# A change to a kernel

A Trainium2 kernel in Tile for eight cores. Each change is traced through the code before it is run; then its result is given, and at the end why.

## The inputs

From the reference program:

~~~python
D_MODEL = 1024
BATCH = 1
SEQ = 512
DEPTH = 2
N_MIXERS = 2
N_SUB = 3
D_FF = 2816
MLSTM_HEADS = 8
MLSTM_DQK = D_MODEL // (2 * MLSTM_HEADS)
MLSTM_DV = D_MODEL // MLSTM_HEADS
MLSTM_CHUNK = 64
CONV_WIDTH = 4
MLSTM_QK_COLS = 2 * MLSTM_HEADS * MLSTM_DQK
MLSTM_V_COLS = MLSTM_HEADS * MLSTM_DV
MLSTM_PROJ = MLSTM_QK_COLS + 2 * MLSTM_V_COLS + 2 * MLSTM_HEADS
DIL_GROUPS = ((128, 1), (512, 4), (2048, 16))
N_GROUPS = len(DIL_GROUPS)
ATTN_HEADS = 8
ATTN_HEAD_DIM = D_MODEL // ATTN_HEADS
ATTN_PROJ = N_GROUPS * 3 * ATTN_HEADS * ATTN_HEAD_DIM
ALPHA = (2 * DEPTH) ** 0.25
BETA = (8 * DEPTH) ** -0.25
LN_EPS = 1e-5
RMS_EPS = 1e-6
N_MLSTM_LAYERS = (DEPTH + 1) // 2
N_ATTN_LAYERS = DEPTH // 2
kernel_name = 'hybrid_mlstm_dilated_attn_macaron_deepnorm_adaln'
~~~

The reference program's inputs, by name, type and shape, before any split over the cores:

~~~text
x: bfloat16 [1, 512, 1024]
c: bfloat16 [1, 1024]
ada_w: bfloat16 [2, 1024, 9216]
ada_b: bfloat16 [2, 9216]
ln_g: bfloat16 [2, 3, 1024]
ln_b: bfloat16 [2, 3, 1024]
ffn_w_in: bfloat16 [2, 2, 1024, 5632]
ffn_w_out: bfloat16 [2, 2, 2816, 1024]
mlstm_w_in: bfloat16 [1, 1024, 3088]
mlstm_gate_bias: bfloat16 [1, 16]
mlstm_conv_w: bfloat16 [1, 4, 1024]
mlstm_head_gain: bfloat16 [1, 1024]
mlstm_w_out: bfloat16 [1, 1024, 1024]
attn_w_in: bfloat16 [1, 1024, 9216]
attn_w_out: bfloat16 [1, 1024, 1024]
~~~

## The kernel

This version passes the check below. Parts that the changes do not touch are left out, as marked.

~~~python
import ml_dtypes
import numpy as np
from concourse import bass, mybir
F32 = mybir.dt.float32
BF = mybir.dt.bfloat16
I32 = mybir.dt.int32
OP = mybir.AluOpType
AF = mybir.ActivationFunctionType
AX = mybir.AxisListType
ALPHA = 4.0 ** 0.25
LN_EPS = 1e-5
RMS_EPS = 1e-6
NEG = -1.0e30
LOG1P = (0.99999893, -0.49988376, 0.33125863, -0.23573773, 0.1505704, -0.06759748, 0.01453925)
RSQ = (1.87641343, -1.2517366, 0.37532364)
RSA, RSB = RSQ[1] / RSQ[2], RSQ[0] / RSQ[2]
CORES = ("core_a", "core_b", "hbm")
def input_shard_spec():
    return {
        "c": (None, CORES),
        "ada_w": (None, CORES, None),
        "ffn_w_out": (None, None, CORES, None),
        "mlstm_w_out": (None, CORES, None),
        "attn_w_out": (None, CORES, None),
        "mlstm_head_gain": (None, CORES),
    }
def _consts():
    p = np.arange(128)[:, None]
    f = np.arange(128)[None, :]
    ident = (p == f).astype(np.float32)
    utri = (p <= f).astype(np.float32)
    m0 = np.concatenate([np.where(f >= p, 0, NEG), np.where(f <= p, 0, NEG)], 1)
# ... lines 33 to 37 left out
    cmask = np.where(p <= f, 0, 1.0e30).astype(np.float32)
    return ident, utri, cmask, np.concatenate([m0] + ms, 1).astype(ml_dtypes.bfloat16)
WINDOW = 0.0
class Emit:
    HOP = 0.15
    def __init__(self, limits):
        self.free = dict(P=0.0, V=0.0, S=0.0, G=0.0)
        self.limits = {k: [0.0] * v for k, v in limits.items()}
        self.parked = []
        self.tasks = []
        self.n = 0
        self.now = 0.0
        self.tset = None
    def spawn(self, gen, ready, prio):
        self.n += 1
        self._step([gen, ready, prio, self.n, None], first=True)
    def event(self):
        return {"t": None}
    def done(self):
        return {"t": self.now}
    def fire(self, ev, dt=0.0):
        ev["t"] = self.now + dt
    def release(self, tag):
        self.limits[tag].append(self.now)
    def _step(self, task, first=False):
        try:
            task[4] = next(task[0]) if first else task[0].send(self.now)
        except StopIteration:
            return
        self.tasks.append(task)
    def switch(self, req):
        return 1.28 if req[0][1:] and req[0] != self.tset else 0.0
# ... lines 70 to 107 left out
JIT = [[0, 0, 0, 0], [0, 0, 0, 0], [0, 0, 0, 0], [0, 0, 0, 0], [-1, 0, 0, 0], [0, 0, 0, 0]]
BY_PE = [[0, 0, 0, 0], [1, 1, 1, 1], [0, 0, 0, 0], [0, 0, 0, 0], [1, 0, 1, 1], [0, 0, 0, 1]]
ZA = [1, 1, 1, 1, 0, 1, 1, 1, 1, 1, 1, 1, 1, 1, 1, 1, 1, 0, 1, 0, 1, 1, 1, 0]
PK, PC = 6, 0.5
OFF = dict(f=16, m=-8, a=-8, p=-4)
def kernel(tc, ins, outs):
    nc = tc.nc
    V, S, G, T = nc.vector, nc.scalar, nc.gpsimd, nc.tensor
    out = outs[0]
    GRP = [list(range(8))]
# ... lines 118 to 124 left out
    with tc.sbuf_pool(name="wp", bufs=1) as wp, tc.sbuf_pool(name="sb", bufs=1) as sb, tc.psum_pool(name="ps", bufs=1) as ps:
        depth = [8]
        issued = []
        def dma(**kw):
            ins_ = nc.sync.dma_start(**kw).ins
            if depth[0] < 8 and len(issued) >= depth[0]:
                tc.add_manual_dep(ins_, issued[-depth[0]].name,
                                  mybir.DependencyInfo(mybir.DependencyClass.Sync, mybir.DependencyReason.DATA), reason="load pacing")
            issued.append(ins_)
        dma2 = nc.scalar.dma_start
        def psA():
            return ps.tile([128, 2, 128], F32, name="pA", tag="pA", bufs=3)
        def psB():
            return ps.tile([128, 4, 128], F32, name="pB", tag="pB", bufs=2)
        def psC():
            return ps.tile([128, 512], F32, name="pC", tag="pX", bufs=3)
        def psS():
            return ps.tile([128, 512], F32, name="pC", tag="pX", bufs=3)
        ccr = wp.tile([128, 1], BF, name="ccr")
        dma(out=ccr[:], in_=ins["c"][0, :].rearrange("(p o) -> p o", o=1), allow_slow_non_contiguous=True)
        ident = wp.tile([128, 128], BF, name="ident")
        adat = {}
        def load_ada(k):
            l, s = divmod(k, 3)
            adat[k] = wp.tile([128, 24, 128], BF, name=f"ada{k}", tag="ada", bufs=2)
            n = 3 if k == 0 else 4
            w = 24 // n
            for h in range(n):
                def piece(h=h, load=dma2 if k == 0 and h < 2 else dma):
                    load(out=adat[k][:, w * h:w * h + w, :],
                         in_=ins["ada_w"][l, :, 3072 * s + 128 * w * h:3072 * s + 128 * w * (h + 1)].rearrange("p (j f) -> p j f", j=w))
                if k == 0 and h == 2:
                    return piece
                piece()
        x_sb = wp.tile([64, 1024], BF, name="x_sb")
        ada0_gate = load_ada(0)
        dma2(out=ident[:], in_=c_idb[:, :])
        pid = nc.sync.partition_id()
        dma(out=x_sb[:], in_=ins["x"][0].rearrange("(c q) d -> c q d", c=4)[:, bass.ds(pid * 16, 16), :])
        prow = wp.tile([96, 128], BF, name="prow")
        grow = wp.tile([5, 128], BF, name="grow")
        arow = wp.tile([72, 2, 128], BF, name="arow")
        dma2(out=arow[:], in_=ins["ada_b"].rearrange("l (j f) -> j l f", f=128))
        wi, wo = {}, {}
        def load_ffn(i):
            l, s = divmod(i, 2)
            wi[i] = wp.tile([128, 8, 2, 352], BF, name=f"wi{i}", tag="wi", bufs=2)
            wo[i] = wp.tile([128, 3, 1024], BF, name=f"wo{i}", tag="wo", bufs=2)
# ... lines 173 to 182 left out
            for m in range(3):
                M = 128 if m < 2 else 96
                dma(out=wo[i][0:M, m, :], in_=w2[128 * m:128 * m + M, :])
        wm = wp.tile([128, 8, 386], BF, name="wm")
        wmo = wp.tile([128, 1024], BF, name="wmo")
        brow = wp.tile([1, 2], BF, name="brow")
        wa = wp.tile([128, 8, 9, 128], BF, name="wa")
        wao = wp.tile([128, 1024], BF, name="wao")
        utri = wp.tile([128, 128], F32, name="utri")
        nutri = wp.tile([128, 128], F32, name="nutri")
        cmask = wp.tile([128, 128], F32, name="cmask")
        identf = wp.tile([128, 128], F32, name="identf")
        maskf = wp.tile([128, 1280], BF, name="maskf")
        def load_mlstm():
            src = ins["mlstm_w_in"][0].rearrange("(k p) f -> p k f", p=128)
            dma(out=grow[4:5, :], in_=ins["mlstm_head_gain"][:, :])
            dma(out=grow[0:4, 0:64], in_=ins["mlstm_conv_w"][0, :, bass.ds(pid * 64, 64)])
            dma(out=grow[0:4, 64:128], in_=ins["mlstm_conv_w"][0, :, bass.ds(pid * 64 + 512, 64)])
            dma(out=wm[:, :, 0:64], in_=src[:, :, bass.ds(pid * 64, 64)])
            dma(out=wm[:, :, 64:128], in_=src[:, :, bass.ds(pid * 64 + 512, 64)])
            for h in range(2):
                for o in range(2):
                    dma(out=wm[:, 4 * h:4 * h + 4, 128 + 128 * o:256 + 128 * o],
                        in_=src[:, 4 * h:4 * h + 4, bass.ds(pid * 128 + 1024 * (o + 1), 128)])
            for t in range(2):
                dma(out=wm[:, :, 384 + t:385 + t], in_=src[:, :, bass.ds(pid + 3072 + 8 * t, 1)], allow_slow_non_contiguous=True)
                dma(out=brow[:, t:t + 1], in_=ins["mlstm_gate_bias"][:, bass.ds(pid + 8 * t, 1)])
            dma(out=identf[:], in_=c_id[:, :])
            dma(out=utri[:], in_=c_ut[:, :])
            dma(out=nutri[:], in_=c_nut[:, :])
            dma(out=cmask[:], in_=c_cm[:, :])
            dma(out=wmo[:], in_=ins["mlstm_w_out"][0])
        def load_attn():
            src = ins["attn_w_in"][0].rearrange("(k p) (j f) -> p k j f", p=128, f=1024)
            for k in range(8):
                for j in range(0, 9, 3):
                    dma(out=wa[:, k, j:j + 3, :], in_=src[:, k, j:j + 3, bass.ds(pid * 128, 128)])
            dma(out=wao[:], in_=ins["attn_w_out"][0])
            dma(out=maskf[:], in_=c_mk[:, :])
        onesl = wp.tile([128, 128], BF, name="onesl")
        onesb = wp.tile([128, 128], BF, name="onesb")
        onesf = wp.tile([128, 128], F32, name="onesf")
        zrow = wp.tile([128, 128], F32, name="zrow")
        qkp = wp.tile([128, 3 + 512], BF, name="qkp")
        kT = wp.tile([128, 3, 512], BF, name="kT")
        vR = wp.tile([128, 4, 3, 128], BF, name="vR")
        mqk = wp.tile([64, 4, 2, 128], BF, name="mqk")
        mvR = wp.tile([128, 4, 129], BF, name="mvR")
        gcol = wp.tile([128, 4], F32, name="gcol")
        V.memset(onesb[:], 1.0)
        V.memset(onesl[:], 1.0 / 1024.0)
        V.memset(onesf[:], 1.0)
        ghalf = wp.tile([128, 1], F32, name="ghalf")
        lneps = wp.tile([128, 1], F32, name="lneps")
        V.memset(lneps[:], float(np.log(RMS_EPS)))
        mhalf = wp.tile([128, 1], F32, name="mhalf")
        V.memset(mhalf[:], -0.5)
        V.memset(zrow[:], 0.0)
        V.memset(qkp[:, 0:3], 0.0)
        V.memset(mvR[:, :, 128:129], 1.0)
        pcol = wp.tile([128, 96], F32, name="pcol")
        acol = wp.tile([128, 144], F32, name="acol")
        palpha = wp.tile([128, 96], F32, name="palpha")
        xT = wp.tile([128, 8, 4, 16], F32, name="xT")
        cond = wp.tile([128, 1], BF, name="cond")
        cdiag = wp.tile([128, 4, 128], BF, name="cdiag")
        def lng(k):
            return pcol[:, 8 * k:8 * k + 8]
        def lnb(k):
            return pcol[:, 48 + 8 * k:56 + 8 * k]
        arecv = [wp.tile([128, 8, 24 if k else 16], F32, name=f"arecv{k}") for k in range(6)]
        grecv = wp.tile([128, 8, 8], F32, name="grecv")
        rsb = [[wp.tile([128, 8, 8, 16], BF, name=f"rs{i}_{c}") for c in range(4)] for i in range(2)]
        agb = [[wp.tile([128, 8, 8, 16], BF, name=f"ag{i}_{c}") for c in range(4)] for i in range(2)]
        orecv = [agb[0][c][:].rearrange("p R g r -> p R (g r)") for c in range(4)]
        xr = [[wp.tile([128, 8, 16], F32, name=f"xr{i}_{c}") for c in range(4)] for i in range(2)]
        shared = [t[:] for t in arecv + [grecv] + rsb[0] + rsb[1] + agb[0] + agb[1]]
        def bc(ap):
            return ap.unsqueeze(2).to_broadcast([128, 8, 16])
        def bs(ap):
            return ap.unsqueeze(1).to_broadcast([128, 8, 16])
        mods = {}
        mst = {}
        EM = Emit(dict(pA=3, pB=2, pX=3, op=1, snd=3, post=3, ffn=2, cell=3, att=2))
        ev_h = {(k, c): EM.event() for k in range(6) for c in range(4)}
        ev_m = [EM.event() for _ in range(6)]
        ev_par, ev_m0 = EM.event(), EM.event()
        ev_in = {(k, c): EM.event() for k in range(6) for c in range(4)}
        for k in (1, 4):
            ev_in[(k, -1)] = EM.event()
            ev_in[(k, -1)]["t"] = 0.0
        ev_conv, ev_k, ev_v, ev_v4 = ([EM.event() for _ in range(4)] for _ in range(4))
        ev_ak = {(c, g): EM.event() for c in range(4) for g in range(3)}
        def exch():
            return 2.4 if 18 < EM.now < 90 else 1.9
        AO = 20
        def PR(k, c, ty):
            return PK * k + PC * c + OFF[ty] + JIT[k][c]
        ENG = mybir.EngineType
        with tc.collective(replica_groups=GRP, shared_outs=shared, sems=59) as cc, \
                tc.manual_schedule(engines={ENG.PE, ENG.Activation, ENG.DVE, ENG.Pool, ENG.SP}):
            nxt = iter(list(cc.sems))
            depth[0] = 4
            load_ffn(0)
            ada0_gate()
            depth[0] = 4
            load_ada(1)
            load_mlstm()
            depth[0] = 2
            load_ada(2)
            load_ffn(1)
            load_ada(3)
            load_ffn(2)
            depth[0] = 3
            load_ada(4)
            load_attn()
            load_ada(5)
            load_ffn(3)
            def bcast(dst, src, acq, **kw):
                sem = next(nxt)
                inc = cc.remote_dma_broadcast_einops(dst, src, remote_sem=sem, **kw)
                cc.wait_inc(sem, inc, acquire=[acq])
            def t_start():
                yield ("Ss", 0.2)
                warm = wp.tile([128, 1], F32, name="warm")
                S.activation(warm[:], onesf[:, 0:1], AF.Silu)
                yield ("S", 0.2)
                S.activation(cond[:], ccr[:], AF.Silu)
                EM.spawn(t_ada(0, 0, 16, None, t_mod0), 3.6, -5)
                EM.spawn(t_ada(0, 16, 24, grecv, t_gate0), 17.5, -2)
                dma2(out=prow[0:48, :], in_=ins["ln_g"].rearrange("l s (g f) -> (l s g) f", f=128))
                dma2(out=prow[48:96, :], in_=ins["ln_b"].rearrange("l s (g f) -> (l s g) f", f=128))
            def t_warm():
                yield ("acq", "pB")
                yield ("P", 3.5)
                pw = psB()
                for _ in range(33):
                    T.matmul(pw[:, 0, :], lhsT=onesb[:], rhs=onesl[:], start=True, stop=True)
                EM.release("pB")
            def t_x():
                yield ("acq", "pX")
                yield ("P", 0.5)
                px = psC()
                for g in range(8):
                    T.matmul(px[:, 64 * g:64 * g + 64], lhsT=x_sb[:, 128 * g:128 * g + 128], rhs=ident[0:64, 0:64], start=True, stop=True)
                yield ("S", 0.5)
                S.activation(xT[:].rearrange("p g c r -> p (g c r)"), px[:], AF.Copy)
                EM.release("pX")
                for c in range(4):
                    EM.spawn(t_h0(c), EM.now, c)
            def t_bias():
                yield ("acq", "pX")
                yield ("P", 0.2)
                pp = psC()
                for l in range(2):
                    T.matmul(pp[:, 72 * l:72 * l + 72], lhsT=arow[:, l, :], rhs=ident[0:72, 0:72], start=True, stop=True)
                yield ("V", 0.25)
                V.tensor_copy(acol[:], pp[:, 0:144])
                EM.release("pX")
                yield ("V", 0.13)
                sc = acol[:].rearrange("p (k f) -> p k f", k=6)[:, :, 8:16]
                V.tensor_scalar(sc, sc, 1.0, None, op0=OP.add)
                EM.fire(ev_par)
            def t_param():
                yield ("acq", "pX")
                yield ("P", 0.2)
                pp = psC()
                T.matmul(pp[:, 0:96], lhsT=prow[:], rhs=ident[0:96, 0:96], start=True, stop=True)
                yield ("V", 0.12)
                V.tensor_scalar(pcol[:, 0:48], pp[:, 0:48], RSQ[2], None, op0=OP.mult)
                yield ("V", 0.12)
                V.tensor_copy(pcol[:, 48:96], pp[:, 48:96])
                EM.release("pX")
                yield ("V", 0.12)
                V.tensor_scalar(palpha[:], pcol[:, 0:96], ALPHA, None, op0=OP.mult)
            def t_conv():
                yield ("acq", "pX")
                yield ("P", 0.3)
                pp = psC()
                T.matmul(pp[:, 0:5], lhsT=grow[:], rhs=ident[0:5, 0:5], start=True, stop=True)
                yield ("V", 0.2)
                ccol = wp.tile([128, 5], F32, name="ccol")
                V.tensor_copy(ccol[:], pp[:, 0:5])
                EM.release("pX")
                for j in range(4):
                    yield ("G", 0.34)
                    G.tensor_scalar(cdiag[:, j, :], ident[:], ccol[:, j:j + 1], 0.0, op0=OP.mult, op1=OP.add)
                yield ("G", 0.25)
                G.tensor_scalar(ghalf[:], ccol[:, 4:5], 0.5, 0.0, op0=OP.mult, op1=OP.add)
            def t_ada(k, j0=0, j1=24, recv=None, then=None):
                recv = arecv[k] if recv is None else recv
                yield ("acq", "pX")
                yield ("P", 0.03 * (j1 - j0))
                pa = psS()
                for j in range(j0, j1):
                    T.matmul(pa[:, j:j + 1], lhsT=adat[k][:, j, :], rhs=cond[:], start=True, stop=True)
                yield ("V", 0.1)
                asb = sb.tile([128, 24], F32, name="asb", tag="asb", bufs=2)
                V.tensor_copy(asb[:, 0:j1 - j0], pa[:, j0:j1])
                EM.release("pX")
                yield ("G", 0.15)
                bcast(recv[:], asb[:, 0:j1 - j0], recv[:], repeat="R p f -> S p R f")
                EM.spawn((then or t_mod)(k), EM.now + exch(), PR(k, 0, "p") - AO)
            def t_mod0(k):
                yield ("wait", ev_par)
                m = wp.tile([128, 16], F32, name="mod0")
                yield ("V", 0.22)
                V.tensor_reduce(m[:], arecv[0][:].rearrange("p r f -> p f r"), axis=AX.X, op=OP.add)
                yield ("V", 0.1)
                V.tensor_tensor(m[:], m[:], acol[:, 0:16], op=OP.add)
                mods[0] = [m[:, 8:16], m[:, 0:8], None]
                EM.fire(ev_m0)
            def t_gate0(k):
                yield ("wait", ev_m0)
                gt = wp.tile([128, 8], F32, name="gt0")
                yield ("V", 0.15)
                V.tensor_reduce(gt[:], grecv[:].rearrange("p r f -> p f r"), axis=AX.X, op=OP.add)
                yield ("V", 0.1)
                V.tensor_tensor(gt[:], gt[:], acol[:, 16:24], op=OP.add)
                yield ("V", 0.1)
                V.tensor_scalar(gt[:], gt[:], 0.5, 0.5, op0=OP.mult, op1=OP.add)
                mods[0][2] = gt[:]
                EM.fire(ev_m[0])
            def t_mod(k):
                yield ("wait", ev_par)
                m = wp.tile([128, 24], F32, name=f"mod{k}")
                rv = arecv[k]
                for n, d in ((4, 0.33), (2, 0.26), (1, 0.22)):
                    yield ("G", d)
# ... lines 412 to 414 left out
                A = wp.tile([128, 8], F32, name=f"A{k}")
                Bt = wp.tile([128, 8], F32, name=f"B{k}")
                gt = wp.tile([128, 8], F32, name=f"gt{k}")
# ... lines 418 to 428 left out
            def send_h(k, c, h):
                dst = agb[k % 2][c]
                bcast(dst[:].rearrange("p R g r -> p R (g r)"), h[:], dst[:], repeat="R p f -> S p R f")
                EM.fire(ev_h[(k, c)], exch())
                EM.spawn({1: t_mlstm, 4: t_attn}.get(k, t_ffn)(*((k, c) if k not in (1, 4) else (c,))), EM.now, PR(k, c, {1: "m", 4: "a"}.get(k, "f")))
            def t_h0(c):
                yield ("wait", ev_m0)
                A, B, _ = mods[0]
                h1 = sb.tile([128, 8, 16], F32, name="h1", tag="h1", bufs=3)
                yield ("V", 0.21)
                V.tensor_tensor(h1[:], xT[:, :, c, :], bc(A), op=OP.mult)
                h = sb.tile([128, 128], BF, name="h", tag="h", bufs=3)
# ... lines 441 to 446 left out
            def t_out(k, c, wts, acts, evs):
# ... lines 448 to 453 left out
                snd = sb.tile([128, 8, 8, 16], BF, name="snd", tag="snd", bufs=3)
                done = []
                def evac(hf, pb, ev):
                    yield ("S", 0.5)
                    S.activation(snd[:, :, 4 * hf:4 * hf + 4, :].rearrange("p d g r -> p g d r"),
                                 pb[:].rearrange("p g (d r) -> p g d r", d=8), AF.Copy)
                    EM.release("pB")
                    EM.fire(ev)
# ... lines 462 to 475 left out
                yield ("G", 0.15)
                dst = rsb[k % 2][c]
                bcast(dst[:].rearrange("p R g r -> p R (g r)"), snd[:].rearrange("p d g r -> p d (g r)"), dst[:], rearrange="R p S f -> S p R f")
                EM.release("snd")
                EM.spawn(t_post(k, c), EM.now + exch(), PR(k, c, "p"))
            def t_ffn(k, c):
                i = (k // 3) * 2 + (1 if k % 3 == 2 else 0)
                yield ("wait", ev_h[(k, c)])
                yield ("acq", "ffn")
                hT = agb[k % 2][c]
                acts = [None] * 3
                evs = []
                def act(m, M, pa, ev):
                    yield ("Ss", 0.22)
                    sg = sb.tile([128, 128], F32, name="sg", tag="sg", bufs=4)
                    S.activation(sg[0:M, :], pa[0:M, 0, :], AF.Silu)
                    yield ("V", 0.22)
                    a = sb.tile([128, 128], BF, name="act", tag="act", bufs=6)
                    V.tensor_tensor(a[0:M, :], sg[0:M, :], pa[0:M, 1, :], op=OP.mult)
                    acts[m] = a[0:M, :]
                    EM.release("pA")
                    EM.fire(ev)
                evs += [EM.event() for _ in range(3)]
                EM.spawn(t_out(k, c, [wo[i][0:128, 0, :], wo[i][0:128, 1, :], wo[i][0:96, 2, :]], acts, evs), EM.now, PR(k, c, "f"))
                for m in range(3):
                    M = 128 if m < 2 else 96
# ... lines 502 to 509 left out
            def t_mlstm(c):
                k = 1
                yield ("wait", ev_h[(k, c)])
                yield ("acq", "cell")
                hT = agb[1][c][:].rearrange("p R g r -> p (R g r)")
                yield ("acq", "pX")
                yield ("P", 0.57)
                pv = psC()
                for kk in range(8):
                    T.matmul(pv[:, 256:258], lhsT=hT[:, kk::8], rhs=wm[:, kk, 384:386], start=kk == 0, stop=False)
                T.matmul(pv[:, 256:258], lhsT=onesb[0:1, :], rhs=brow[:], start=False, stop=True)
                ev_g, ev_q, ev_so, ev_i, ev_gt = (EM.event() for _ in range(5))
                R = {}
                def vo():
# ... lines 524 to 526 left out
                    yield ("S", 0.2)
                    S.activation(mvR[:, c, 0:128], pv[:, 0:128], AF.Copy)
                    yield ("S", 0.2)
                    so = sb.tile([128, 128], F32, name="so", tag="so", bufs=3)
# ... lines 531 to 540 left out
                def qk():
                    yield ("acq", "pA")
                    yield ("P", 0.55)
                    pa = ps.tile([128, 4, 128], F32, name="pA", tag="pA", bufs=3)
                    for kk in range(8):
                        T.matmul(pa[:, 0, :], lhsT=wm[:, kk, 0:128], rhs=hT[:, kk::8], start=kk == 0, stop=kk == 7)
                    yield ("S", 0.2)
                    S.activation(qkp[:, 3 + 128 * c:131 + 128 * c], pa[:, 0, :], AF.Copy)
                    if c:
                        yield ("wait", ev_conv[c - 1])
# ... lines 551 to 556 left out
                    th = sb.tile([64, 2, 128], F32, name="cth", tag="cth", bufs=1)
# ... lines 558 to 565 left out
                gt = sb.tile([128, 2], F32, name="gates", tag="gates", bufs=4)
                EM.spawn(qk(), EM.now, PR(k, c, "m"))
                EM.spawn(vo(), EM.now, PR(k, c, "m"))
                def irow():
                    yield ("G", 0.26)
                    li = sb.tile([128, 128], F32, name="li", tag="li", bufs=2)
                    G.tensor_scalar(li[:], onesf[:], gt[:, 0:1], 0.0, op0=OP.mult, op1=OP.add)
                    R["li"] = li
                    EM.fire(ev_i)
                sm = sb.tile([128, 12], F32, name="gsm", tag="gsm", bufs=4)
# ... lines 576 to 585 left out
                S.activation(e, sm[:, 0:1], AF.Exp, scale=-1.0)
                EM.spawn(irow(), EM.now - 0.4, PR(k, c, "m"))
                yield ("V", 0.07, 0)
                V.tensor_tensor(e2, e, e, op=OP.mult)
                yield ("V", 0.07, 0)
                V.tensor_scalar(pd_, e, -c5, -c4, op0=OP.mult, op1=OP.add)
                yield ("V", 0.07, 0)
                V.tensor_scalar(pb_, e, -c3, -c2, op0=OP.mult, op1=OP.add)
                yield ("V", 0.07, 0)
                V.scalar_tensor_tensor(pd_, e2, -c6, pd_, op0=OP.mult, op1=OP.add)
                yield ("V", 0.07, 0)
                V.tensor_scalar(pa_, e, -c1, -c0, op0=OP.mult, op1=OP.add)
                yield ("V", 0.07)
                V.tensor_scalar(mf, f, 0.0, None, op0=OP.min)
                yield ("V", 0.07)
                V.tensor_scalar(pd_, pd_, e2, pb_, op0=OP.mult, op1=OP.add)
                yield ("V", 0.07)
                V.tensor_scalar(pd_, pd_, e2, pa_, op0=OP.mult, op1=OP.add)
                yield ("V", 0.07)
                V.tensor_scalar(lf, pd_, e, mf, op0=OP.mult, op1=OP.add)
                yield ("S", 0.29)
                lfr = sb.tile([128, 128], F32, name="lfr", tag="lfr", bufs=2)
                S.activation(lfr[:], onesf[:], AF.Copy, scale=lf)
                yield ("wait", ev_i)
                yield ("acq", "pX")
                yield ("P", 0.9)
                pf = psC()
                T.matmul(pf[:, 0:128], lhsT=R["li"][:], rhs=identf[:], start=True, stop=False)
                T.matmul(pf[:, 0:128], lhsT=lfr[:], rhs=nutri[:], start=False, stop=True)
                T.matmul(pf[:, 128:129], lhsT=utri[:], rhs=lf, start=True, stop=True)
                T.matmul(pf[:, 129:130], lhsT=onesf[:], rhs=lf, start=True, stop=True)
                yield ("wait", ev_in[(k, c - 1)])
                Mr = sb.tile([128, 128], F32, name="Mr", tag="Mr", bufs=3)
                Cn = wp.tile([128, 2], F32, name=f"carry{c}")
                col = sb.tile([128, 8], F32, name="mcol", tag="mcol", bufs=4)
                if c == 0:
                    Cp, Mp = zrow[:, 0:1], zrow[:, 0:1]
                else:
                    Cp = mst["C"]
                    yield ("V", 0.07)
                    V.tensor_tensor(col[:, 0:1], mst["M"], Cp, op=OP.add)
                    Mp = col[:, 0:1]
                yield ("V", 0.07, 0)
                V.tensor_tensor(sm[:, 6:7], gt[:, 0:1], pf[:, 128:129], op=OP.subtract)
                yield ("V", 0.38)
                V.tensor_tensor_scan(Mr[:], pf[:, 0:128], zrow[:], Mp, op0=OP.max, op1=OP.add)
                yield ("V", 0.08, 0)
                V.tensor_tensor(Cn[:, 0:1], pf[:, 129:130], Cp, op=OP.add)
                yield ("V", 0.08, 0)
                V.tensor_tensor(Cn[:, 1:2], Mr[:, 127:128], Cp, op=OP.subtract)
                mst["C"], mst["M"] = Cn[:, 0:1], Cn[:, 1:2]
                yield ("V", 0.25)
                D0 = sb.tile([128, 128], F32, name="D", tag="D", bufs=5)
                V.scalar_tensor_tensor(D0[:], Mr[:], sm[:, 6:7], cmask[:], op0=OP.subtract, op1=OP.max)
                EM.fire(ev_in[(k, c)])
                if c:
                    yield ("G", 0.25)
                    bias = sb.tile([128, 4], F32, name="mbias", tag="mbias", bufs=4)
                    G.tensor_scalar(bias[:, 0:c], gcol[:, 0:c], Cp, 0.0, op0=OP.add, op1=OP.add)
                yield ("G", 0.16)
                G.tensor_tensor(gcol[:, c:c + 1], sm[:, 6:7], Cp, op=OP.subtract)
                def guard():
                    yield ("G", 0.36)
                    dj = sb.tile([128, 128], F32, name="dj", tag="dj", bufs=2)
                    G.tensor_tensor(dj[:], Mr[:], identf[:], op=OP.mult)
                    yield ("S", 0.25)
                    S.activation(dj[:], dj[:], AF.Copy, accum_out=col[:, 1:2])
                    yield ("S", 0.12)
                    S.activation(col[:, 4:5], pf[:, 128:129], AF.Identity, bias=col[:, 1:2])
                    EM.release("pX")
                    yield ("Se", 0.12)
                    S.activation(col[:, 2:3], col[:, 4:5], AF.Exp, scale=-2.0, bias=lneps[:])
                    EM.fire(ev_g)
                EM.spawn(guard(), EM.now, PR(k, c, "m"))
                Ds = {}
                yield ("wait", ev_q)
                for tk in [c] + list(range(c)):
                    if tk == c:
                        D = D0
                        yield ("Se", 0.2, 0)
                        S.activation(D[:], D[:], AF.Exp, scale=-1.0)
                    else:
                        D = sb.tile([128, 128], F32, name="D", tag="D", bufs=5)
                        yield ("Se", 0.29, 0)
                        S.activation(D[:], Mr[:], AF.Exp, scale=-1.0, bias=bias[:, tk:tk + 1])
                    Ds[tk] = D
                yield ("acq", "pB")
                yield ("P", 0.07 * (c + 1))
                pS = psB()
                for tk in range(c + 1):
                    T.matmul(pS[:, tk, :], lhsT=mqk[:, tk, 1, :], rhs=mqk[:, c, 0, :], start=True, stop=True)
                sDs = []
                for tk in range(c + 1):
                    yield ("V", 0.21, 0)
                    sD = sb.tile([128, 128], BF, name="sD", tag="sD", bufs=5)
                    V.scalar_tensor_tensor(sD[:], pS[:, tk, :], 0.125 * 0.25, Ds[tk][:], op0=OP.mult, op1=OP.mult)
                    sDs.append(sD)
                EM.release("pB")
                yield ("wait", ev_so)
                yield ("acq", "pA")
                yield ("P", 0.07 * (c + 1))
                pn = psA()
                pnf = pn[:].rearrange("p a b -> p (a b)")
                for tk in range(c + 1):
                    T.matmul(pnf[:, 0:129], lhsT=sDs[tk][:], rhs=mvR[:, tk, :], start=tk == 0, stop=tk == c)
                den = sb.tile([128, 4], F32, name="den", tag="den", bufs=4)
                yield ("S", 0.12)
                S.activation(den[:, 0:1], pnf[:, 128:129], AF.Square, scale=RMS_EPS ** 0.5)
                yield ("S", 0.25)
                junk = sb.tile([128, 128], F32, name="junk", tag="junk", bufs=2)
                S.activation(junk[:], pnf[:, 0:128], AF.Square, scale=128.0 ** -0.5, accum_out=col[:, 3:4])
                yield ("wait", ev_g)
                yield ("V", 0.07)
                V.scalar_tensor_tensor(den[:, 1:2], den[:, 0:1], col[:, 2:3], col[:, 3:4], op0=OP.max, op1=OP.add)
                yield ("G", 0.5)
                G.tensor_tensor(den[:, 2:3], den[:, 1:2], mhalf[:], op=OP.pow)
                yield ("V", 0.25)
                yr = sb.tile([128, 128], BF, name="yr", tag="yr", bufs=2)
                V.scalar_tensor_tensor(yr[:], pnf[:, 0:128], den[:, 2:3], R["so"][:], op0=OP.mult, op1=OP.mult)
                EM.release("pA")
                yield ("acq", "pA")
                yield ("P", 0.1)
                pt = ps.tile([128, 4, 128], BF, name="pT", tag="pA", bufs=3)
                T.transpose(pt[:, 0, :], yr[:], ident[:])
                yield ("S", 0.29)
                yy = sb.tile([128, 128], BF, name="yy", tag="yy", bufs=3)
                S.activation(yy[:], pt[:, 0, :], AF.Copy, scale=ghalf[:])
                EM.release("pA")
                EM.release("cell")
                EM.spawn(t_out(1, c, [wmo[:]], [yy[:]], [EM.done()]), EM.now, PR(k, c, "m"))
            def t_attn(c):
                k = 4
                yield ("wait", ev_h[(k, c)])
                yield ("acq", "cell")
                hT = agb[0][c][:].rearrange("p R g r -> p (R g r)")
                qs = sb.tile([128, 3, 128], BF, name="aq", tag="aq", bufs=3)
                qev = []
                def ev(g, pa, e):
                    yield ("S", 0.2)
                    S.activation(qs[:, g, :], pa[:, 0, :], AF.Copy)
                    yield ("S", 0.2)
                    S.activation(kT[:, g, 128 * c:128 * c + 128], pa[:, 1, :], AF.Copy)
                    EM.release("pA")
                    EM.fire(e)
                for g in range(3):
                    yield ("acq", "pA")
                    yield ("P", 1.05, 0)
                    pa = psA()
                    for t in range(2):
                        for kk in range(8):
                            T.matmul(pa[:, t, :], lhsT=wa[:, kk, 3 * g + t, :], rhs=hT[:, kk::8], start=kk == 0, stop=kk == 7)
                    qev.append(EM.event())
                    EM.spawn(ev(g, pa, qev[-1]), EM.now, PR(k, c, "a"))
                yield ("acq", "pB")
                yield ("P", 1.6, 0)
                pv = psB()
                for kk in range(8):
                    T.matmul(pv[:, 0:3, :], lhsT=hT[:, kk::8], rhs=wa[:, kk, 2::3, :], start=kk == 0, stop=kk == 7)
                vev = EM.event()
                def vcopy():
                    yield ("S", 0.45)
                    S.activation(vR[:, c, :, :], pv[:, 0:3, :], AF.Copy)
                    EM.release("pB")
                    EM.fire(vev)
                EM.spawn(vcopy(), EM.now, PR(k, c, "a"))
                n0 = min(c, 1) + 1
                ns = [n0, c + 1, c + 1]
                offs = [0, n0, n0 + c + 1]
                nt = sum(ns)
                yield ("acq", "att")
                sc = sb.tile([128, 10, 128], F32, name="asc", tag="asc", bufs=2)
                mx = sb.tile([128, 8], F32, name="amx", tag="amx", bufs=2)
                mo = [0 if n0 == 2 else 128, 256 + 128 * (3 - c), 768 + 128 * (3 - c)]
                mev = []
                def score(g, e):
# ... lines 761 to 767 left out
                    pS = psC()
                    T.matmul(pS[:, 0:n], lhsT=qs[:, g, :], rhs=kT[:, g, 128 * (c + 1) - n:128 * (c + 1)], start=True, stop=True)
                    yield ("V", 0.1 + 0.135 * ns[g])
                    V.tensor_tensor_reduce(out=sc[:, offs[g]:offs[g] + ns[g], :].rearrange("p a b -> p (a b)"), in0=pS[:, 0:n], in1=maskf[:, mo[g]:mo[g] + n],
# ... lines 772 to 779 left out
                yield ("V", 0.08)
                V.tensor_reduce(mx[:, 3:4], mx[:, 0:3], axis=AX.X, op=OP.max, negate=True)
                yield ("Se", 0.2 + 0.095 * nt)
                P = sb.tile([128, 10, 128], BF, name="aP", tag="aP", bufs=2)
# ... lines 784 to 787 left out
                dg = sb.tile([128, 128], BF, name="adg", tag="adg", bufs=2)
                V.tensor_scalar(dg[:], ident[:], mx[:, 5:6], None, op0=OP.mult)
                PT = sb.tile([128, 10, 128], BF, name="aPT", tag="aPT", bufs=2)
                tev = []
                def pt_copy(b0, b1, pt, e, n):
                    if n % 2 == 0:
                        yield ("V", 0.1 + 0.135 * (b1 - b0))
                        V.tensor_copy(PT[:, b0:b1, :], pt[:, 0:128 * (b1 - b0)].rearrange("p (a b) -> p a b", b=128))
                    else:
                        yield ("S", 0.2 + 0.095 * (b1 - b0))
                        S.activation(PT[:, b0:b1, :], pt[:, 0:128 * (b1 - b0)].rearrange("p (a b) -> p a b", b=128), AF.Copy)
                    EM.release("pX")
                    EM.fire(e)
                for n, b0 in enumerate(range(0, nt, 4)):
                    b1 = min(nt, b0 + 4)
                    yield ("acq", "pX")
                    yield ("P", 0.07 * (b1 - b0), 0)
                    pt = psC()
                    for b in range(b0, b1):
                        T.matmul(pt[:, 128 * (b - b0):128 * (b - b0) + 128], lhsT=P[:, b, :], rhs=dg[:], start=True, stop=True)
                    tev.append(EM.event())
                    EM.spawn(pt_copy(b0, b1, pt, tev[-1], n), EM.now, PR(k, c, "a"))
                yield ("wait", vev)
                if c:
# ... lines 812 to 824 left out
                oT = sb.tile([128, 128], BF, name="aoT", tag="aoT", bufs=2)
                S.activation(oT[:], po[:, 0, :], AF.Copy)
                EM.release("pA")
                EM.release("cell")
                EM.release("att")
                EM.spawn(t_out(4, c, [wao[:]], [oT[:]], [EM.done()]), EM.now, PR(k, c, "a"))
            def t_post(k, c):
                recv = rsb[k % 2][c]
                yield ("wait", ev_m[k])
                gt = mods[k][2]
                yield ("acq", "post")
                z = sb.tile([128, 8, 16], F32, name="z", tag="z", bufs=3)
                by_pe = BY_PE[k][c]
                if by_pe:
# ... lines 839 to 841 left out
                    for R in range(8):
                        T.matmul(st[:, 0:128], lhsT=ident[:], rhs=recv[:, R, :, :], start=R == 0, stop=R == 7)
                    yield ("V", 0.24)
                    V.tensor_tensor(z[:], st[:, 0:128].rearrange("p (g r) -> p g r", g=8), bc(gt), op=OP.mult)
                else:
                    s1 = sb.tile([128, 4, 128], BF, name="s1", tag="s1", bufs=1)
                    s2 = sb.tile([128, 2, 128], BF, name="s2", tag="s2", bufs=2)
# ... lines 849 to 859 left out
                zz = sb.tile([128, 2, 8, 16], BF, name="zz", tag="zz", bufs=3)
                ev_sq = EM.event()
                def square():
                    yield ("S", 0.2)
                    S.activation(zz[:, 1], z[:], AF.Square)
                    EM.fire(ev_sq)
# ... lines 866 to 876 left out
                w = sb.tile([128, 6, 16], F32, name="stw", tag="stw", bufs=3)
                mu, e2, v, y, t, m2 = st[:, 128:144], st[:, 144:160], w[:, 1, :], w[:, 2, :], w[:, 3, :], w[:, 0, :]
                zc = sb.tile([128, 8, 16], F32, name="zc", tag="zc", bufs=3)
                yield ("S", 0.08)
                S.activation(m2, mu, AF.Square)
                yield ("V", 0.09, 0)
                V.scalar_tensor_tensor(v, e2, LN_EPS, m2, op0=OP.add, op1=OP.subtract)
                yield ("V", 0.24, 0)
                V.tensor_tensor(zc[:], z[:], bs(mu), op=OP.subtract)
                EM.release("pX")
                yield ("V", 0.08, 0)
                V.tensor_scalar(y.bitcast(I32), v.bitcast(I32), -0.5, float(0x5F3759DF), op0=OP.mult, op1=OP.add)
                last = k == 5
                zA = sb.tile([128, 8, 16], F32, name="zA", tag="zA", bufs=3)
                if not last:
                    yield ("wait", ev_m[k + 1])
                A = lng(5) if last else mods[k + 1][0]
                B = lnb(5) if last else mods[k + 1][1]
                ev_za = EM.event()
                def scaled(eng, tag, dt):
                    yield (tag, dt)
                    eng.tensor_tensor(zA[:], zc[:], bc(A), op=OP.mult)
                    EM.fire(ev_za)
                if ZA[4 * k + c]:
                    EM.spawn(scaled(G, "G", 0.41), EM.now, PR(k, c, "p"))
                else:
                    EM.spawn(scaled(V, "V", 0.2), EM.now - EM.HOP, PR(k, c, "p"))
                yield ("V", 0.08)
                V.tensor_tensor(t, y, y, op=OP.mult)
                yield ("V", 0.08)
                V.tensor_tensor(t, t, v, op=OP.mult)
                yield ("V", 0.08)
                V.scalar_tensor_tensor(t, t, RSA, t, op0=OP.add, op1=OP.mult)
                yield ("V", 0.08)
                V.scalar_tensor_tensor(y, t, RSB, y, op0=OP.add, op1=OP.mult)
                yield ("wait", ev_za)
                if not last:
                    h1 = sb.tile([128, 8, 16], F32, name="h1", tag="h1", bufs=3)
                    yield ("V", 0.2)
                    V.tensor_tensor(h1[:], zA[:], bs(y), op=OP.mult)
                    h = sb.tile([128, 128], BF, name="h", tag="h", bufs=3)
                    hv = h[:].rearrange("p (r g) -> p g r", g=8) if k + 1 in (1, 4) else h[:].rearrange("p (g r) -> p g r", g=8)
                    yield ("V", 0.2)
                    V.tensor_tensor(hv, h1[:], bc(B), op=OP.add)
                    yield ("G", 0.15)
                    send_h(k + 1, c, h)
                    zn = sb.tile([128, 8, 16], F32, name="zn", tag="zn", bufs=3)
                    yield ("G", 0.36)
                    G.tensor_tensor(zn[:], zc[:], bs(y), op=OP.mult)
                    yield ("G", 0.36)
                    G.tensor_tensor(zn[:], zn[:], bc(palpha[:, 8 * k:8 * k + 8]), op=OP.mult)
                    yield ("G", 0.36)
                    G.tensor_tensor(xr[(k + 1) % 2][c][:], zn[:], bc(palpha[:, 48 + 8 * k:56 + 8 * k]), op=OP.add)
                    EM.release("post")
                else:
                    yield ("V", 0.2)
                    V.tensor_tensor(zA[:], zA[:], bs(y), op=OP.mult)
                    yield ("V", 0.2)
                    ob = sb.tile([128, 16, 8], BF, name="fo", tag="fo", bufs=2)
                    V.tensor_tensor(ob[:].rearrange("p r g -> p g r"), zA[:], bc(B), op=OP.add)
                    yield ("acq", "pX")
                    yield ("P", 0.1)
                    pt = psC()
                    T.matmul(pt[:, 0:128], lhsT=ob[:].rearrange("p r g -> p (r g)"), rhs=ident[:], start=True, stop=True)
                    yield ("S", 0.2)
                    fs = sb.tile([128, 128], BF, name="fs", tag="fs", bufs=2)
                    S.activation(fs[:], pt[:, 0:128], AF.Copy)
                    EM.release("pX")
                    EM.release("post")
                    yield ("G", 0.15)
                    bcast(orecv[c], fs[:], agb[0][c][:], repeat="R p f -> S p R f")
                    dst = out[0, 128 * c:128 * c + 128, :].rearrange("(R r) (g p) -> (r g) R p", R=8, g=8)
                    nc.sync.dma_start(out=dst[:, 0:4, :], in_=orecv[c][:, 0:4, :])
                    nc.sync.dma_start(out=dst[:, 4:8, :], in_=orecv[c][:, 4:8, :])
            EM.spawn(t_start(), 3.0, -8)
            EM.spawn(t_warm(), 6.6, -3)
            EM.spawn(t_bias(), 4.0, -6)
            EM.spawn(t_param(), 10.0, -2)
            EM.spawn(t_x(), 5.0, -4)
            EM.spawn(t_conv(), 24.0, 3)
            for k, r in ((1, 18.5), (2, 36.0), (3, 56.0), (4, 80.0), (5, 100.0)):
                EM.spawn(t_ada(k), r, PR(k, 0, "p") - AO)
            EM.run()
            mst["est"] = max(EM.free.values())
            print("EMIT estimate", EM.free)
            print("EVH", " ".join("%d%d:%.0f" % (k, c, (ev_h[(k,c)]["t"] or 0)) for k in range(6) for c in range(4)))
~~~

## The check

Each version is built for the chip and then run in the instruction-level simulator with its race detector on. The run must end, and the outputs must be finite and agree with the reference within bounds. A version can fail by a data race, a semaphore race, a deadlock, NaN or inf, wrong values, a read of memory that it has not written, or a refusal by the build. The simulator fills memory that was never written with NaN and refuses most reads of bytes that still belong to an earlier tile. Tile gives a tile its slot at its first write; tiles of one tag take their slots in the order in which the code first writes them, while other ready work may be reordered; a deadlock over slots is found when the kernel is built.

## Change 1, to the kernel above

~~~diff
--- before.py
+++ after.py
@@ -254,9 +254,10 @@
         grecv = wp.tile([128, 8, 8], F32, name="grecv")
         rsb = [[wp.tile([128, 8, 8, 16], BF, name=f"rs{i}_{c}") for c in range(4)] for i in range(2)]
         agb = [[wp.tile([128, 8, 8, 16], BF, name=f"ag{i}_{c}") for c in range(4)] for i in range(2)]
-        orecv = [agb[0][c][:].rearrange("p R g r -> p R (g r)") for c in range(4)]
+        orb = [wp.tile([128, 8, 256], BF, name=f"or{i}") for i in range(2)]
+        orecv = [orb[c // 2][64 * (c % 2):64 * (c % 2) + 64, :, :] for c in range(4)]
         xr = [[wp.tile([128, 8, 16], F32, name=f"xr{i}_{c}") for c in range(4)] for i in range(2)]
-        shared = [t[:] for t in arecv + [grecv] + rsb[0] + rsb[1] + agb[0] + agb[1]]
+        shared = [t[:] for t in arecv + [grecv] + rsb[0] + rsb[1] + agb[0] + agb[1] + orb]
         def bc(ap):
             return ap.unsqueeze(2).to_broadcast([128, 8, 16])
         def bs(ap):
@@ -692,7 +693,7 @@
                 yield ("S", 0.12)
                 S.activation(den[:, 0:1], pnf[:, 128:129], AF.Square, scale=RMS_EPS ** 0.5)
                 yield ("S", 0.25)
-                junk = sb.tile([128, 128], F32, name="junk", tag="junk", bufs=2)
+                junk = sb.tile([128, 128], F32, name="junk", tag="junk", bufs=1)
                 S.activation(junk[:], pnf[:, 0:128], AF.Square, scale=128.0 ** -0.5, accum_out=col[:, 3:4])
                 yield ("wait", ev_g)
                 yield ("V", 0.07)
@@ -937,17 +938,18 @@
                     yield ("acq", "pX")
                     yield ("P", 0.1)
                     pt = psC()
-                    T.matmul(pt[:, 0:128], lhsT=ob[:].rearrange("p r g -> p (r g)"), rhs=ident[:], start=True, stop=True)
-                    yield ("S", 0.2)
-                    fs = sb.tile([128, 128], BF, name="fs", tag="fs", bufs=2)
-                    S.activation(fs[:], pt[:, 0:128], AF.Copy)
+                    q = 64 * (c % 2)
+                    for j in range(2):
+                        T.matmul(pt[q:q + 64, 128 * j:128 * j + 128], lhsT=ob[:].rearrange("p r g -> p (r g)")[:, j::2], rhs=ident[:], start=True, stop=True)
+                    yield ("S", 0.3)
+                    fs = sb.tile([128, 256], BF, name="fs", tag="fs", bufs=2)
+                    S.activation(fs[q:q + 64, :], pt[q:q + 64, 0:256], AF.Copy)
                     EM.release("pX")
                     EM.release("post")
                     yield ("G", 0.15)
-                    bcast(orecv[c], fs[:], agb[0][c][:], repeat="R p f -> S p R f")
-                    dst = out[0, 128 * c:128 * c + 128, :].rearrange("(R r) (g p) -> (r g) R p", R=8, g=8)
-                    nc.sync.dma_start(out=dst[:, 0:4, :], in_=orecv[c][:, 0:4, :])
-                    nc.sync.dma_start(out=dst[:, 4:8, :], in_=orecv[c][:, 4:8, :])
+                    bcast(orecv[c], fs[q:q + 64, :], orecv[c], repeat="R p f -> S p R f")
+                    dst = out[0, 128 * c:128 * c + 128, :].rearrange("(R r) (g p) -> (r g) R p", R=8, g=4)
+                    nc.sync.dma_start(out=dst, in_=orecv[c])
             EM.spawn(t_start(), 3.0, -8)
             EM.spawn(t_warm(), 6.6, -3)
             EM.spawn(t_bias(), 4.0, -6)
~~~

### Trace

1. Hunks in order.
- `orb` adds two `[128, 8, 256]` BF tiles in `wp`. `orecv[c]` becomes 64 partitions of `orb[c // 2]`, starting at 64 * (c % 2), in place of a view of `agb[0][c]`.
- `shared` gains `orb`.
- `junk`, tag "junk", goes from two slots to one.
- The last block of `t_post` issues two matmuls into 64 partitions of one `psC` bank. `fs` widens to 256 columns, and copy and broadcast take 64 partitions.
- The acquire names `orecv[c]`, and one output DMA replaces two.

2. Indices of `orecv`. c=0 gives `orb[0][0:64]`, c=1 `orb[0][64:128]`, c=2 `orb[1][0:64]`, c=3 `orb[1][64:128]`. The four regions are disjoint, each `[64, 8, 256]`. `[t[:] for t in arecv + [grecv] + ... + orb]` concatenates lists of tiles, so `orb` enters `shared` in the same form as `arecv`.

3. Who writes `orb` before it is read? Only `bcast(orecv[c], fs[q:q + 64, :], orecv[c], repeat="R p f -> S p R f")`. With eight senders R, p = 64 and f = 256, all of `[64, 8, 256]` is filled. `cc.wait_inc(sem, inc, acquire=[acq])` now acquires exactly the region the DMA reads, so the output DMA is ordered behind the arrivals. The acquired name moved together with the destination, so no read is left depending on `agb[0][c]`.

4. Could a remote write from a faster core hit bytes still in use here? No printed line touches `orb` before the final broadcast, and each half receives one broadcast only. c=1's arrivals may overlap the output DMA of c=0, but on partitions 64 to 127 against 0 to 63. The old hazard against layer-4 readers of `agb[0][c]` is gone.

5. Semaphores. `bcast` takes one `next(nxt)`. The calls are 7 from `t_ada` (six k, with k=0 split in two), 24 from `send_h`, assuming the partly unprinted `t_h0` ends in it, 24 from `t_out`, and 4 final ones: 59, equal to `sems=59`. The change alters no count, and no semaphore is shared between broadcasts.

6. Matmul shapes. `ob` is `[128, 16, 8]`, and flat column r * 8 + g. `[:, j::2]` has 64 columns; for j=0 they are 0, 2, ..., 126, for j=1 they are 1, 3, ..., 127. Column i = 4r + g' has g = 2g' + j. The stationary operand is 128 by 64 and the moving one 128 by 128, so the output is 64 by 128, as `pt[q:q + 64, 128 * j:128 * j + 128]` expects. q is 0 or 64, a quadrant start. The Trainium skill's TensorE page allows output starts at 0/32/64/96.

7. Does the second `start=True` damage the first result? Both matmuls write the same bank and quadrants, at columns 0..127 and 128..255. The PSUM page of the Trainium skill says that such a flag clears written-bits and not data, and neither half accumulates further. The copy reads columns 0..255 of the same 64 partitions, all written by these two. TensorE and ScalarE are ordered by Tile through `pt`; matmuls finish in program order. `EM.release("pX")` still follows the copy.

8. Values. After the copy, partition q + 4r + g' holds columns 128j + p, which is feature 256g' + 128j + p = 128g + p. The destination is `"(R r) (g p) -> (r g) R p", R=8, g=4`, so p runs to 256. Row r has stride 1024 and g stride 256, and 4 * 256 = 1024, so (r g) merges into 64 steps of 256. Check r=15, g'=3, j=1: partition q + 63, features 896..1023, row 16R + 15. The element meets its place. Shapes `[64, 8, 256]` agree on both sides.

9. `fs` has only partitions q..q+63 written, and the broadcast reads exactly those. The unwritten half is never read. ScalarE reads PSUM and writes SBUF at the same start partition. The DMA is plain bf16 from the SP queue with contiguous 512-byte runs. Two `fs` slots serve four chunks; the third write waits for the first broadcast's read.

10. `junk` with one slot. Its only access is `S.activation(junk[:], ..., accum_out=col[:, 3:4])`; nothing reads it. Each next write comes from ScalarE itself after the earlier one, so its release depends on no later instruction. No cycle of slots arises.

11. Space, in bytes per partition, printed tiles rounded to 32.
- `wp` weights and constants from `ccr` to `maskf`: 83808.
- `onesl` to `cdiag`: 16416, making 100224.
- `arecv` 4352, `grecv` 256, `rsb` 16384, `agb` 16384, `xr` 4096: 141696.
- Small per-k tiles (`mod`, `A`, `B`, `gt`, `carry`, `warm`, `ccol`): 1248, making 142944.
- `orb`: 2 * 4096 = 8192, making 151136.
- `sb`, from `asb` to `aoT`: 49664 with one `junk`. From `z` to `fs`: 12416. Together 62080.
- Sum: 213216. The usable figure of the Trainium skill's SBUF page is about 208 KiB, 212992.

12. Does that refuse the build? The rounded sum is 224 bytes above a figure given only as approximate. Rounding itself contributes about 660 bytes (`ccr`, `brow`, `qkp`, `mvR`, `gcol`, `ccol`, the `carry` tiles, the one-column tiles, `gates`, `gsm`, `den`, `mbias`), so raw bytes are about 212554, 438 below it. With two `junk` slots even the raw sum would be 213066, above it. The cut of one 512-byte slot is thus just the size that moves the raw sum across the line. Tiles in left-out lines cannot be counted. This stays the open risk; the printed sizes do not settle it.

13. Weighing. Data, order, semaphores and operand rules all close. The riskiest new access is the remote write into half an `orb` tile, closed by `bcast(orecv[c], fs[q:q + 64, :], orecv[c], ...)`, whose acquire covers the bytes read. The remaining danger is a refusal for SBUF space, with the total within a few hundred bytes of the limit and the `junk` cut pointing to a layout trimmed to fit. The forecast is a narrow pass, with refusal for space as the main alternative.

Verdict before the run: it passes the check (chance of passing: 64 in 100).

### Result

The version was refused by the build.

~~~text
ValueError: Not enough space for pool "sb" with 60.625 kb per partition, max_allocated=0 in MemoryType.SB. There was 60.25 kb per partition left
Pool allocated at kernel.py:154
~~~

## Trying a fix

The build refuses pool "sb": it needs 60.625 kb per partition where 60.25 kb is left, so 384 bytes are missing. Steps 11 and 12 left this risk open. The lines that set it off are `orb`, which adds 2 * 4096 bytes to `wp`, and the wider `fs`, whose two slots grow from 512 to 1024 bytes in all; `junk` gives back only 512. A repair has to free at least 384 bytes without giving up the separate landing buffer. Each `fs` slot uses only 64 partitions but reserves its 512 bytes on all 128. Chunks of even and odd c use opposite halves, so one `[128, 256]` tile in `wp` holds two sources at once. Halving `fs` there frees the space and touches no attention or mLSTM tile.

~~~diff
--- before.py
+++ after.py
@@ -256,4 +256,5 @@
         agb = [[wp.tile([128, 8, 8, 16], BF, name=f"ag{i}_{c}") for c in range(4)] for i in range(2)]
         orb = [wp.tile([128, 8, 256], BF, name=f"or{i}") for i in range(2)]
+        fsrc = wp.tile([128, 256], BF, name="fsrc")
         orecv = [orb[c // 2][64 * (c % 2):64 * (c % 2) + 64, :, :] for c in range(4)]
         xr = [[wp.tile([128, 8, 16], F32, name=f"xr{i}_{c}") for c in range(4)] for i in range(2)]
@@ -943,10 +944,9 @@
                         T.matmul(pt[q:q + 64, 128 * j:128 * j + 128], lhsT=ob[:].rearrange("p r g -> p (r g)")[:, j::2], rhs=ident[:], start=True, stop=True)
                     yield ("S", 0.3)
-                    fs = sb.tile([128, 256], BF, name="fs", tag="fs", bufs=2)
-                    S.activation(fs[q:q + 64, :], pt[q:q + 64, 0:256], AF.Copy)
+                    S.activation(fsrc[q:q + 64, :], pt[q:q + 64, 0:256], AF.Copy)
                     EM.release("pX")
                     EM.release("post")
                     yield ("G", 0.15)
-                    bcast(orecv[c], fs[q:q + 64, :], orecv[c], repeat="R p f -> S p R f")
+                    bcast(orecv[c], fsrc[q:q + 64, :], orecv[c], repeat="R p f -> S p R f")
                     dst = out[0, 128 * c:128 * c + 128, :].rearrange("(R r) (g p) -> (r g) R p", R=8, g=4)
                     nc.sync.dma_start(out=dst, in_=orecv[c])
~~~

Pool "sb" falls by 1 kb to 59.625 kb, while `fsrc` lowers what is left to 59.75 kb, so it fits with 128 bytes spare. Chunk 2 overwrites the half of chunk 0, and chunk 3 that of chunk 1; each copy waits for the earlier broadcast's read, as the two slots already required. The main risk is a fault that the refusal hid, such as a broadcast from or into 64 partitions starting at 64. A pass is more likely. Chance of passing: 74 in 100.

The patched version passed the check.

The run confirms that the halved source buffer fits and that no second fault was hidden; it does not measure the 128 spare bytes, and the patched version was not run on a chip. The patch cures the shortage and keeps the landing tiles, the 64-partition broadcast and the single output DMA. It gives up free rotation between two `fs` slots: chunks 0 and 2, and chunks 1 and 3, are now tied to one half each.

## Why change 1 failed

The pools share one space, so every byte that `wp` gains is taken from "sb". The growth of `fs` and the cut of `junk` cancel, and "sb" needed 62080 bytes in the starting kernel too; `orb` alone makes the difference. That kernel was protected because `orecv` was only a view of `agb[0][c]` and cost nothing: by the same arithmetic about 68.25 kb were left for "sb".

On a chip. The build refuses this version, so no program exists and nothing reaches a chip.

The trace in hindsight. Step 12 went wrong. Step 11 had 62080 bytes for "sb", exactly what the build counted, and a sum of 213216, 224 bytes above 212992 (224 minus 16 KiB on the Trainium skill's SBUF page).

Step 12 then set this aside: "raw bytes are about 212554, 438 below it." It assumed without checking that unrounded bytes might decide. Tile pads each SBUF tile to 32 bytes per partition, and only the padded count gives the build's figure: `gates`, `gsm`, `mbias` and `den` alone carry 288 bytes of padding. Tiles in left-out lines could only raise the sum.

Step 12 also read the `junk` cut as fitting the layout to the limit. It merely offsets the wider `fs`; nothing offsets the 8192 bytes of `orb`.

The space left is 160 bytes less than 212992 minus the `wp` total of 151136. The printed lines do not place those 160 bytes.

To carry over. When a change adds tiles, widens them or adds slots in a nearly full SBUF, as when a view of an existing tile becomes new tiles, add every tag's slots at sizes padded to 32 bytes per partition and hold the total against 224 KiB less the 16 KiB scratch. For pools that are open at the same time, with tiles placed without `offset=`, as here, a printed padded sum above that limit is a refusal, and a `bufs` cut counts only after the change's other growth is set against it.
